# A change to a kernel

A Trainium2 kernel in Tile for eight cores. Each change is traced through the code before it is run; then its result is given, and at the end why.

## The inputs

From the reference program:

~~~python
D_MODEL = 1024
BATCH = 1
SEQ = 1024
DEPTH = 2
GRID_W = 64
CTX_LEN = 256
EPS = 1e-6
Q_BLOCK = 128
ROPE_THETA = 10000.0
F32 = jnp.float32
POOL_WINDOWS = (2, 4, 8, 16)
POOL_GROUP = D_MODEL // 8
POOL_WIDTH = POOL_GROUP * len(POOL_WINDOWS)
DIFF_HEADS = 4
DIFF_HEAD_DIM = 64
DIFF_V_DIM = 2 * DIFF_HEAD_DIM
DIFF_QK_WIDTH = DIFF_HEADS * 2 * DIFF_HEAD_DIM
DIFF_WIDTH = DIFF_HEADS * DIFF_V_DIM
AB_IN_WIDTH = POOL_WIDTH + 2 * DIFF_QK_WIDTH + DIFF_WIDTH
AB_OUT_WIDTH = POOL_WIDTH + DIFF_WIDTH
MLA_HEADS = 16
MLA_NOPE = 64
MLA_ROPE = 32
MLA_QK = MLA_NOPE + MLA_ROPE
MLA_V = 64
MLA_Q_RANK = 384
MLA_KV_RANK = 256
FFN_HIDDEN = -(-(8 * D_MODEL) // (3 * 256)) * 256
N_AB = (DEPTH + 1) // 2
N_MLA = DEPTH // 2
kernel_name = "hybrid_pool_diffattn_mla_prefix_dit"
~~~

The reference program's inputs, by name, type and shape, before any split over the cores:

~~~text
x: bfloat16 [1, 1024, 1024]
c: bfloat16 [1, 1024]
ctx: bfloat16 [1, 256, 1024]
c_ctx: bfloat16 [1024]
mod_w: bfloat16 [2, 1024, 6144]
mod_b: bfloat16 [2, 6144]
norm_mix_g: bfloat16 [2, 1024]
norm_ffn_g: bfloat16 [2, 1024]
ffn_w_gate: bfloat16 [2, 1024, 2816]
ffn_w_up: bfloat16 [2, 1024, 2816]
ffn_w_down: bfloat16 [2, 2816, 1024]
ab_w_in: bfloat16 [1, 1024, 2048]
ab_w_out: bfloat16 [1, 1024, 1024]
pool_w: bfloat16 [1, 4, 128, 128]
pool_scale: bfloat16 [1, 512]
diff_q_norm_g: bfloat16 [1, 64]
diff_k_norm_g: bfloat16 [1, 64]
diff_lam_q1: bfloat16 [1, 64]
diff_lam_k1: bfloat16 [1, 64]
diff_lam_q2: bfloat16 [1, 64]
diff_lam_k2: bfloat16 [1, 64]
diff_subln_g: bfloat16 [1, 128]
mla_w_dq: bfloat16 [1, 1024, 384]
mla_q_lat_g: bfloat16 [1, 384]
mla_w_uq: bfloat16 [1, 384, 1536]
mla_w_dkv: bfloat16 [1, 1024, 288]
mla_kv_lat_g: bfloat16 [1, 256]
mla_w_ukv: bfloat16 [1, 256, 2048]
mla_q_norm_g: bfloat16 [1, 96]
mla_k_norm_g: bfloat16 [1, 96]
mla_w_out: bfloat16 [1, 1024, 1024]
~~~

## The kernel

This version passes the check below. Parts that the changes do not touch are left out, as marked.

~~~python
import numpy as np
import concourse.bass as bass
from concourse import mybir
F32 = mybir.dt.float32
BF = mybir.dt.bfloat16
F16 = mybir.dt.float16
FR = mybir.dt.float32r
AF = mybir.ActivationFunctionType
OP = mybir.AluOpType
AX = mybir.AxisListType
ET = mybir.EngineType
DEBUG = False
DBGN = []
P = 128
EPS = 1e-6
GROUPS = [list(range(8))]
KB = 1024
def input_shard_spec():
    return {}
def _rope_tables(n_freq):
    f = (10000.0 ** (-np.arange(n_freq, dtype=np.float32) / np.float32(n_freq))).astype(np.float32)
    t = np.arange(1024)
    ang = np.concatenate([(t // 64).astype(np.float32)[:, None] * f, (t % 64).astype(np.float32)[:, None] * f], -1)
    n = 2 * n_freq
    out = np.zeros((P, 2, 10, n), np.float32)
    out[:, 0, :2] = 1.0
    out[:, 0, 2:] = np.cos(ang).reshape(8, P, n).transpose(1, 0, 2)
    out[:, 1, 2:] = np.sin(ang).reshape(8, P, n).transpose(1, 0, 2)
    return out
# ... lines 30 to 33 left out
        def full(n):
            m = np.zeros((n, n), np.float32)
            for t in range(n):
                lo, hi = max(t - w // 2, 0), min(t - w // 2 + w, n)
                m[lo:hi, t] = 1.0 / (hi - lo)
                m[t, t] -= 1.0
            return m
# ... lines 41 to 47 left out
_SZ = {F32: 4, FR: 4, BF: 2, F16: 2}
class Arena:
    def __init__(self, pool, lo, hi):
        self.pool, self.lo, self.hi, self.cur = pool, lo, hi, lo
    def t(self, shape, dt, name, bufs=1):
        n = _SZ[dt]
        for s in shape[1:]:
            n *= s
        n = (n + 31) // 32 * 32
        assert self.cur + n * bufs <= self.hi, (name, self.cur, n * bufs, self.hi)
        off = self.cur
        self.cur += n * bufs
        if bufs == 1:
            return self.pool.tile(shape, dt, name=name, tag=name, offset=off, bufs=1)
        return [self.pool.tile(shape, dt, name=f"{name}_{i}", tag=f"{name}_{i}", offset=off + i * n, bufs=1) for i in range(bufs)]
def kernel(tc, ins, outs):
    nc = tc.nc
    V, A, G, T, SY = nc.vector, nc.scalar, nc.gpsimd, nc.tensor, nc.sync
    out = outs[0]
    def dbg(name, ap):
        if DEBUG:
            d = nc.dram_tensor("dbg_" + name, list(ap.shape), ap.dtype if ap.dtype != FR else F32, kind="Internal")
            G.dma_start(out=d[tuple(slice(None) for _ in ap.shape)], in_=ap if ap.dtype != FR else ap.bitcast(F32))
            DBGN.append("dbg_" + name)
    def bc(ap, axis, n):
        u = ap.unsqueeze(axis)
        s = list(u.shape)
        s[axis] = n
        return u.to_broadcast(s)
    def allgather(pairs):
        with tc.collective(replica_groups=GROUPS, shared_outs=[d for d, _ in pairs], sems=1) as cc:
            (rv,) = cc.sems
            for d, s in pairs:
                cc.remote_dma_broadcast_einops(d, s, remote_sem=rv, repeat="R p f -> S p R f")
            cc.wait_inc(rv, 16 * len(pairs), acquire=[d for d, _ in pairs])
    def alltoall(dst, src):
        with tc.collective(replica_groups=GROUPS, shared_outs=[dst], sems=1) as cc:
            (rv,) = cc.sems
            cc.remote_dma_broadcast_einops(dst, src, remote_sem=rv, rearrange="R p S f -> S p R f")
            cc.wait_inc(rv, 16, acquire=[dst])
    def rsqrt(dst, src, scale, tmp):
        A.activation(tmp, src, AF.Ln, bias=epsc[0:src.shape[0], :], scale=scale)
        A.activation(dst, tmp, AF.Exp, scale=-0.5)
    def dep(a, b, sync=True):
        tc.add_manual_dep(a.ins, b.ins.name, mybir.DependencyInfo(
            mybir.DependencyClass.Sync if sync else mybir.DependencyClass.NoSync, mybir.DependencyReason.DATA), reason="order")
# ... lines 94 to 99 left out
    with ExitStack() as es:
        pp = es.enter_context(tc.sbuf_pool(name="pp", bufs=1))
        big = es.enter_context(tc.sbuf_pool(name="big", bufs=1))
        psp = es.enter_context(tc.psum_pool(name="psp", bufs=1))
        def bank(i, shape, dt, name):
            return psp.tile(shape, dt, name=name, tag=f"b{i}", bufs=1)
        NRING, NG = 8, 11
        RING0, WD0, LW0, C0, TOP = 0, 64 * KB, 108 * KB, 137 * KB, 196 * KB
        A.preload_act_table_set("natural_log_exp_and_others")
        ident32 = pp.tile([P, P], F32, name="ident32")
        identb = pp.tile([P, P], BF, name="identb")
        ident16 = pp.tile([P, P], F16, name="ident16")
        onesr = pp.tile([P, P], FR, name="onesr")
        epsc = pp.tile([P, 1], F32, name="epsc")
        rowsA = pp.tile([48, P], BF, name="rowsA")
        rowsB = pp.tile([96, P], BF, name="rowsB")
        SY.dma_start(out=rowsA[0:8, :], in_=ins["c"][0].rearrange("(k p) -> k p", p=P))
        A.dma_start(out=ident32[:], in_=eye_d[:, :])
        A.dma_start(out=rowsA[8:16, :], in_=ins["c_ctx"].rearrange("(k p) -> k p", p=P))
# ... lines 119 to 122 left out
        vecA = pp.tile([P, 48], F32, name="vecA")
        vecB = pp.tile([P, 96], F32, name="vecB")
        mv = pp.tile([P, 8, 4], F16, name="mv")
        modl = [pp.tile([P, 48, 2], F32, name=f"mod{l}") for l in range(2)]
        G1 = [pp.tile([P, 8, 2], F32, name=f"G1_{l}") for l in range(2)]
        G2 = [pp.tile([P, 8, 2], F32, name=f"G2_{l}") for l in range(2)]
        neglam = pp.tile([P, 1], F32, name="neglam")
        sublng = pp.tile([P, 1], F32, name="sublng")
        hT = pp.tile([P, 8, 160], F32, name="hT")
        sh1 = pp.tile([P, 8, 2], F16, name="sh1")
        shF = [pp.tile([P, 8, 2], F16, name=f"shF{l}") for l in range(2)]
        brow = pp.tile([2, 672], F16, name="brow")
        msk = pp.tile([2, 160], F32, name="msk")
        lg = pp.tile([5, P], BF, name="lg")
        def wslice(w, lo, n):
            return w[:, bass.ds(lo, n)].rearrange("(k p) f -> p k f", p=P)
# ... lines 139 to 161 left out
        def load_x(i):
            src = ins["ctx"][0] if i == 0 else ins["x"][0, (i - 1) * 256:i * 256]
            return SY.dma_start(out=xt[i][:], in_=src.rearrange("(t p) f -> p t f", p=P))
# ... lines 165 to 210 left out
        PQ = l0.t([P, 10, 320], F32, "PQ")
        qkn = l0.t([P, 10, 2, 65], F32, "qkn")
        UD = l0.t([P, 10, 2, 64], F16, "UD")
        VA = l0.t([P, 10, 129], F16, "VA")
        QT = l0.t([P, 1280], FR, "QT")
        KT = l0.t([P, 1280], FR, "KT")
# ... lines 217 to 225 left out
        def mod_mms(pm, wm, parts):
            for hf in range(2):
                for q in range(8 * parts):
                    k, hl = q // parts, q % parts
                    T.matmul(pm[:, hf * 2:hf * 2 + 2], wm[:, k, hf * 128:(hf + 1) * 128], mv[:, k, hl * 2:hl * 2 + 2],
                             start=(q == 0), stop=(q == 8 * parts - 1))
        def x_tile(t, eng):
            xti = xt[t // 2][:, t % 2, :]
            pt = bank(2 + t % 2, [P, 8, 128], BF, f"ptx{t}")
            for k in range(8):
                T.transpose(out=pt[:, k, :], in_=xti[:, k * 128:(k + 1) * 128], identity=identb[:])
            if eng is A:
                A.activation(xT[:, :, t * 128:(t + 1) * 128], pt[:], AF.Copy)
            else:
                V.tensor_copy(xT[:, :, t * 128:(t + 1) * 128], pt[:])
        def rope_tab(i, hf):
            sl = slice(hf * 32, hf * 32 + 32)
            so = slice(32 - hf * 32, 64 - hf * 32)
            G.tensor_tensor(tC[:, :, i, sl], rope0[:, 0], bc(growf[:, i, sl], 1, 10), OP.mult)
            G.tensor_tensor(tS[:, :, i, sl], rope0[:, 1], bc((ngrow if hf == 0 else growf)[:, i, so], 1, 10), OP.mult)
        def proj_tile(t):
            v = 1 if t < 2 else 0
            pj = bank(4 + t % 2, [P, 512], F32, f"pj{t}")
            for k in range(8):
                T.matmul(pj[:, 0:320], xT[:, k, t * 128:(t + 1) * 128], wp[v][:, k, :], start=(k == 0), stop=(k == 7))
            rs = rsx[:, t:t + 1] if t < 2 else mr0[:, t - 2, 4:5]
            V.scalar_tensor_tensor(PQ[:, t], pj[:, 0:320], rs, shW[:, v], op0=OP.mult, op1=OP.add)
# ... lines 253 to 266 left out
        def tr_pair(g, n):
            pt = bank(6 + n % 2, [P, 2, 2, 128], F32, f"ptq{g}")
            for b in range(2):
                for i in range(2):
                    T.transpose(out=pt[0:65, b, i, :], in_=qkn[:, 2 * g + i, b, :], identity=ident32[:])
            A.activation(KT[0:65, g * 256:(g + 1) * 256], pt[0:65, 1].rearrange("p a b -> p (a b)"), AF.Copy)
            A.activation(QT[0:65, g * 256:(g + 1) * 256], pt[0:65, 0].rearrange("p a b -> p (a b)"), AF.Copy)
# ... lines 274 to 395 left out
        PT_ = wdA.t([P, 10, 256], F16, "PT", bufs=2)
# ... lines 397 to 400 left out
        def gated(d):
            if gate[0] is not None:
                dep(d, gate[0])
            return d
# ... lines 405 to 407 left out
        def load_gu(l, c):
            o = RING0 + (c % NRING) * 8 * KB
            g_ = big.tile([P, 8, 256], BF, name=f"wg{l}_{c}", tag=f"wg{l}_{c}", offset=o, bufs=1)
            u_ = big.tile([P, 8, 256], BF, name=f"wu{l}_{c}", tag=f"wu{l}_{c}", offset=o + 4 * KB, bufs=1)
            gated(SY.dma_start(out=g_[:], in_=ins["ffn_w_gate"][l, :, c * 256:(c + 1) * 256].rearrange("(k p) f -> p k f", p=P)))
            gated(SY.dma_start(out=u_[:], in_=ins["ffn_w_up"][l, :, c * 256:(c + 1) * 256].rearrange("(k p) f -> p k f", p=P)))
            wg_t[l, c], wu_t[l, c] = g_, u_
# ... lines 415 to 447 left out
        for b in range(5):
            dst = modl[0][:, 16 + 16 * b:32 + 16 * b, :] if b < 2 else modl[1][:, 16 * (b - 2):16 * (b - 1), :]
            G.tensor_copy(dst.rearrange("p (r h) v -> p r (h v)", h=2), mrx[:, :, 4 * b:4 * b + 4])
        G.tensor_tensor(modl[0][:, 16:48, :], modl[0][:, 16:48, :], bc(vecB[:, 16:48], 2, 2), OP.add)
        G.tensor_tensor(modl[1][:], modl[1][:], bc(vecB[:, 48:96], 2, 2), OP.add)
        V.scalar_tensor_tensor(G2[0][:], modl[0][:, 32:40, :], 1.0, bc(vecA[:, 32:40], 2, 2), op0=OP.add, op1=OP.mult)
        V.scalar_tensor_tensor(G1[1][:], modl[1][:, 8:16, :], 1.0, bc(vecA[:, 24:32], 2, 2), op0=OP.add, op1=OP.mult)
        V.scalar_tensor_tensor(G2[1][:], modl[1][:, 32:40, :], 1.0, bc(vecA[:, 40:48], 2, 2), op0=OP.add, op1=OP.mult)
        V.tensor_copy(sh1[:], modl[1][:, 0:8, :])
        for l in range(2):
# ... lines 458 to 463 left out
        def nk(u):
            return 2 if u == 0 else 10
        def max_pieces(n):
            u = units[n]
            out_ = []
            for qi in range(2):
# ... lines 470 to 472 left out
                for c in range(nch):
                    def f(qi=qi, t=t, c=c, nch=nch):
                        w = min(512, w_all - c * 512)
                        sn = bank(sncnt[0] % 3, [P, 512], F32, f"sn{sncnt[0]}")
                        sncnt[0] += 1
                        T.matmul(sn[:, 0:w], QT[:, t * 128:(t + 1) * 128], KT[:, c * 512:c * 512 + w], start=True, stop=True)
                        mxt = mx_[(2 * n + qi) % 3]
                        V.reduce_max(mxt[:, c:c + 1], sn[:, 0:w], axis=AX.X)
                        if c == nch - 1:
                            V.reduce_max(mn_[n % 3][:, qi, 64:65], mxt[:, 0:nch], axis=AX.X, negate=True)
                    out_.append(f)
            return out_
        def max_tr(n):
            u = units[n]
            pm = bank(6, [P, 2, 128], F32, f"pmn{n}")
            for qi in range(2):
                T.transpose(out=pm[0:65, qi, :], in_=mn_[n % 3][:, qi, :], identity=ident32[:])
            A.activation(QT[64:65, u * 256:(u + 1) * 256], pm[64:65].rearrange("p a b -> p (a b)"), AF.Copy)
        def st_group(n, g):
            u = units[n]
            st = bank(3 + stcnt[0] % 2, [P, 2, 256], F32, f"st{stcnt[0]}")
            stcnt[0] += 1
            for j in range(2):
                i = 2 * g + j
                T.matmul(st[:, j, :], KT[:, i * 128:(i + 1) * 128], QT[:, u * 256:(u + 1) * 256], start=True, stop=True)
            A.activation(PT_[n % 2][:, 2 * g:2 * g + 2, :], st[:], AF.Exp)
        def pv_pieces(n):
            u = units[n]
            po = bank(5, [P, 2, 256], F32, f"po{n}")
            out_ = []
            for qi in range(2):
                for i in range(nk(u)):
                    def f(qi=qi, i=i):
                        T.matmul(po[:, qi, 0:129], PT_[n % 2][:, i, qi * 128:(qi + 1) * 128], VA[:, i, :], start=(i == 0), stop=(i == nk(u) - 1))
                    out_.append(f)
            def fin():
                V.reciprocal(rc_[n % 2][:].unsqueeze(2), po[:, :, 128:129])
                V.tensor_tensor(on_[n % 2][:], po[:, :, 0:128], bc(rc_[n % 2][:], 2, 128), OP.mult)
            def tr():
                pt = bank(7, [P, 2, 128], F16, f"pto{n}")
                for qi in range(2):
                    T.transpose(out=pt[:, qi, :], in_=on_[n % 2][:, qi, :], identity=ident16[:])
                if u == 0:
                    A.activation(osend[:, :, 128:160], pt[:].rearrange("p t (s f) -> p (t s) f", s=4), AF.Copy)
                else:
                    A.activation(osend[:, 2 * u - 2:2 * u, 0:128], pt[:], AF.Copy)
            return out_, fin, tr
        pw_ = {}
        def wo_mm(ms, ks):
            for m in ms:
                if m // 3 not in pw_:
                    pw_[m // 3] = bank((6, 5, 7)[m // 3], [P, 3, 160], F32, f"pwo{m // 3}")
            for k in ks:
                for m in ms:
                    T.matmul(pw_[m // 3][:, m % 3, :], wo[:, k, m * 128:(m + 1) * 128], mix[:, k, :], start=(k == 0 and m % 3 == 0),
                             stop=(k == 7), skip_group_check=True)
        def own_tokens():
            ptx = bank(0, [P, 8, 128], BF, "ptxo")
            for k in range(8):
                T.transpose(out=ptx[:, k, :], in_=xo[:, k * 128:(k + 1) * 128], identity=identb[:])
            V.tensor_copy(xTo[:, :, 0:128], ptx[:])
            ptc = bank(1, [P, 8, 128], BF, "ptco")
            for k in range(8):
                T.transpose(out=ptc[:, k, 0:32], in_=co[:, k * 128:(k + 1) * 128], identity=identb[0:32, 0:32])
            V.tensor_copy(xTo[:, :, 128:160], ptc[:, :, 0:32])
        fb = {}
        def ffn_bias(l, br, bk):
            nv = 2 if l == 0 else 1
            pb = bank(bk, [2, 2, 256], F32, f"pfb{l}")
            for i, w_ in enumerate((wg_t[l, 0], wu_t[l, 0])):
                for k in range(8):
                    T.matmul(pb[0:nv, i, :], shF[l][:, k, 0:nv], w_[:, k, :], start=(k == 0), stop=(k == 7))
            A.activation(br[:], pb[0:nv].rearrange("v a b -> v (a b)"), AF.Copy)
            fb[l] = br
        def l1_bias0():
            pb = bank(2, [2, 512], F32, "pb0")
            for k in range(8):
                T.matmul(pb[:, 0:288], sh1[:, k, :], wdkv[:, k, :], start=(k == 0), stop=(k == 7))
            V.tensor_copy(brow[:, 0:288], pb[:, 0:288])
        def l1_bias1():
            pb2 = bank(7, [2, 512], F32, "pb1")
            for k in range(8):
                T.matmul(pb2[:, 0:384], sh1[:, k, :], wdq[:, k, :], start=(k == 0), stop=(k == 7))
            V.tensor_copy(brow[:, 288:672], pb2[:, 0:384])
        def warm(n, bk, nm):
            pj = bank(bk, [P, 4, 128], F32, "warm" + nm)
            for _ in range(n):
                T.matmul(pj[:], ident16[:], bc(ident16[:], 1, 4), start=True, stop=True)
        def ffn_tiles(l, NT, ar):
            t = {}
            t["fT"] = ar.t([P, 8, NT], F16, f"fT{l}")
            t["hid"] = ar.t([P, 22, NT], F16, f"hid{l}")
            t["br"] = ar.t([2 if l == 0 else 1, 512], F16, f"br{l}")
            return t
        wd_t = {}
        stt = {}
        def load_wd(l, b):
            w_ = big.tile([P, 22, 256], BF, name=f"wd{l}_{b}", tag=f"wd{l}_{b}", offset=WD0 + b * 11 * KB, bufs=1)
            for q in range(2):
                gated(SY.dma_start(out=w_[:, q * 11:(q + 1) * 11], in_=ins["ffn_w_down"][l, q * 1408:(q + 1) * 1408, b * 256:(b + 1) * 256].rearrange("(k p) f -> p k f", p=P)))
            wd_t[l, b] = w_
        def ffn(l, NT, ar, tt, residual, filler, started, after_gu, pre_block, after_block):
            nv = 2 if NT > 128 else 1
            Gv, mod = G2[l], modl[l]
            fT, hid = tt["fT"], tt["hid"]
            hsq = ar.t([P, 8, NT], FR, f"hsqf{l}")
            hg = ar.t([P, 8, NT], F32, f"hgf{l}")
            hGf = ar.t([P, 8, NT], F16, f"hGf{l}")
            rs = ar.t([P, NT], F32, f"rsf{l}")
# ... lines 582 to 589 left out
            def gu_banks(c):
                pgu[c] = (bank(1 + c % 2, [P, 2, NT], F32, f"pg{l}_{c}"), bank(3 + c % 2, [P, 2, NT], F32, f"pu{l}_{c}"))
            ORD = [0, 3, 6, 1, 4, 7, 2, 5]
            def gu_k(c, k, src, fin):
                for w_, p_ in zip((wg_t[l, c], wu_t[l, c]), pgu[c]):
                    for i in range(2):
                        T.matmul(p_[:, i, :], w_[:, k, i * 128:(i + 1) * 128], src[:, k, :], start=(k == ORD[0] and i == 0), stop=(fin and k == ORD[7]),
                                 skip_group_check=True)
            def first(k):
                if k == ORD[0]:
                    gu_banks(0)
                T.matmul(pss[:, 0:NT], onesr[:], hsq[:, k], start=(k == ORD[0]), stop=(k == ORD[7]))
                gu_k(0, k, hGf, False)
            LAG = 3
            for n, m in enumerate(ORD):
                residual(m)
                A.activation(hsq[:, m], hT[:, m, 0:NT], AF.Square)
                if n % 2:
                    A.activation(hGf[:, m, 0:128], hT[:, m, 0:128], AF.Copy, scale=Gv[:, m, 0:1])
                else:
                    V.tensor_scalar(hGf[:, m, 0:128], hT[:, m, 0:128], Gv[:, m, 0:1], None, op0=OP.mult)
                if NT > 128:
                    G.tensor_scalar(hGf[:, m, 128:NT], hT[:, m, 128:NT], Gv[:, m, 1:2], None, op0=OP.mult)
                if n >= LAG:
                    first(ORD[n - LAG])
            for k in ORD[8 - LAG:]:
                first(k)
            filler()
            A.activation(ln[:], pss[:, 0:NT], AF.Ln, bias=epsc[:], scale=1.0 / 1024)
            if nv == 2:
                A.activation(stf[:], ln[0:2, :], AF.Exp, scale=0.5)
                V.tensor_tensor(st2[:], stf[:], msk[:], OP.mult)
            else:
                A.activation(st2[:], ln[0:1, :], AF.Exp, scale=0.5)
            A.activation(rs[:], ln[:], AF.Exp, scale=-0.5)
            for gi in range(2):
                for i in range(2):
                    o = gi * 256 + i * 128
                    T.matmul(pgu[0][gi][:, i, :], fb[l][:, o:o + 128], st2[:], start=False, stop=True, skip_group_check=True)
            for n, k in enumerate(ORD):
                V.tensor_tensor(hg[:, k], hT[:, k, 0:NT], rs[:], OP.mult)
                if n % 2:
                    A.activation(fT[:, k, 0:128], hg[:, k, 0:128], AF.Identity, scale=Gv[:, k, 0:1], bias=mod[:, 24 + k, 0:1])
                else:
                    V.tensor_scalar(fT[:, k, 0:128], hg[:, k, 0:128], Gv[:, k, 0:1], mod[:, 24 + k, 0:1], op0=OP.mult, op1=OP.add)
                if NT > 128:
                    G.tensor_scalar(fT[:, k, 128:NT], hg[:, k, 128:NT], Gv[:, k, 1:2], mod[:, 24 + k, 1:2], op0=OP.mult, op1=OP.add)
            for i in range(2):
                V.tensor_tensor(tgu[i][:], pgu[0][i][:], bc(rs[:], 1, 2), OP.mult)
            for c in range(NG):
                if c == 0:
                    g_in, u_in = tgu
                    started()
                else:
                    gu_banks(c)
                    g_in, u_in = pgu[c]
                    if c == 1:
                        for k in ORD:
                            gu_k(c, k, fT, True)
                    else:
                        for w_, p_ in ((wg_t[l, c], g_in), (wu_t[l, c], u_in)):
                            for i in range(2):
                                for k in range(8):
                                    T.matmul(p_[:, i, :], w_[:, k, i * 128:(i + 1) * 128], fT[:, k, :], start=(k == 0), stop=(k == 7))
                if c < 3:
                    load_gu(l, NRING + c)
                elif c < 7 and l == 0:
                    load_wd(l, c - 3)
                sg, gu = sg_[c % 2], gu_[c % 2]
                A.activation(sg[:], g_in[:], AF.Exp, scale=-1.0)
                A.activation(sg[:], sg[:], AF.Ln, bias=1.0)
                A.activation(sg[:], sg[:], AF.Exp, scale=-1.0)
                V.tensor_tensor(gu[:], g_in[:], sg[:], OP.mult)
                V.tensor_tensor(hid[:, 2 * c:2 * c + 2], gu[:], u_in[:], OP.mult)
            after_gu()
            wd = [wd_t[l, b] for b in range(4)]
            for b in range(4):
                pds = [bank(5 + i, [P, NT], F32, f"pd{l}_{b}_{i}") for i in range(2)]
                for i in range(2):
                    m = 2 * b + i
                    for j in range(22):
                        T.matmul(pds[i][:], wd[b][:, j, i * 128:(i + 1) * 128], hid[:, j, :], start=(j == 0), stop=(j == 21))
                    stt[m] = V.scalar_tensor_tensor(hT[:, m, 0:128], pds[i][:, 0:128], modl[l][:, 40 + m, 0:1], hT[:, m, 0:128], op0=OP.mult, op1=OP.add)
                    if NT > 128:
                        V.scalar_tensor_tensor(hT[:, m, 128:NT], pds[i][:, 128:NT], modl[l][:, 40 + m, 1:2], hT[:, m, 128:NT], op0=OP.mult, op1=OP.add)
# ... lines 675 to 679 left out
        def l1_loads():
# ... lines 681 to 690 left out
            wo1 = st1["wo1"] = big.tile([P, 8, 1024], BF, name="wo1", tag="wo1", offset=LW0, bufs=1)
# ... lines 692 to 722 left out
        def l1_lat():
            lgT, wukf, wuqf = st1["lgT"], st1["wukf"], st1["wuqf"]
            plg = bank(7, [P, 512], BF, "plg")
            T.transpose(out=plg[:, 0:5], in_=lg[:, :], identity=identb[0:5, 0:5])
            V.tensor_copy(lgT[:], plg[:, 0:5])
            for i in range(2):
                G.tensor_scalar(st1["wukf"][:, i], wukv[:, i], lgT[:, i:i + 1], None, op0=OP.mult)
            for i in range(3):
                G.tensor_scalar(st1["wuqf"][:, i], wuq[:, i], lgT[:, 2 + i:3 + i], None, op0=OP.mult)
        def l1_down_banks():
            st1["pss"] = bank(0, [P, 512], F32, "pss1")
            st1["pc"] = bank(1, [P, 2, 160], F32, "pc")
            st1["pkr"] = bank(2, [P, 512], F32, "pkr")
            st1["pq"] = bank(3, [P, 3, 128], F32, "pq")
        def l1_scale(ar, m):
            hG, hsq = st1["hG"], st1["hsq1"][m]
            V.tensor_scalar(hG[:, m, 0:128], hT[:, m, 0:128], G1[1][:, m, 0:1], None, op0=OP.mult)
            V.tensor_scalar(hG[:, m, 128:160], hT[:, m, 128:160], G1[1][:, m, 1:2], None, op0=OP.mult)
            A.activation(hsq[:], hT[:, m], AF.Square)
        def l1_down(ar, m):
            hG, hsq = st1["hG"], st1["hsq1"][m]
            if m == 0:
                l1_down_banks()
            T.matmul(st1["pss"][:, 0:160], onesr[:], hsq[:], start=(m == 0), stop=(m == 7))
            for i in range(2):
                T.matmul(st1["pc"][:, i, :], wdkv[:, m, i * 128:(i + 1) * 128], hG[:, m, :], start=(m == 0 and i == 0), stop=False, skip_group_check=True)
            T.matmul(st1["pkr"][0:32, 0:160], wdkv[:, m, 256:288], hG[:, m, :], start=(m == 0), stop=False, skip_group_check=True)
            for i in range(3):
                T.matmul(st1["pq"][:, i, :], wdq[:, m, i * 128:(i + 1) * 128], hG[:, m, 0:128], start=(m == 0 and i == 0), stop=False, skip_group_check=True)
        def after_attn0():
# ... lines 753 to 760 left out
            for g in range(2):
# ... lines 762 to 764 left out
                pss = bank(3 + g, [P, 512], F32, f"psso{g}")
                T.matmul(pss[:, 0:320], onesr[:], osq[:, s].rearrange("p a b -> p (a b)"), start=True, stop=True)
                rsqrt(ors[:, s].rearrange("p a b -> p (a b)"), pss[:, 0:320], 1.0 / 128, oln[:, s].rearrange("p a b -> p (a b)"))
                V.scalar_tensor_tensor(mix[:, 4 + 2 * g:6 + 2 * g, :], oc[:, s], sublng[:, 0:1], ors[:, s], op0=OP.mult, op1=OP.mult)
            ffn_bias(0, f0t["br"], 1)
            def res(m):
                wo_mm([m], range(4, 8))
                p_ = pw_[m // 3][:, m % 3, :]
                V.scalar_tensor_tensor(hT[:, m, 0:128], p_[:, 0:128], modl[0][:, 16 + m, 0:1], xTo[:, m, 0:128], op0=OP.mult, op1=OP.add)
                V.scalar_tensor_tensor(hT[:, m, 128:160], p_[:, 128:160], modl[0][:, 16 + m, 1:2], xTo[:, m, 128:160], op0=OP.mult, op1=OP.add)
            ffn(0, 160, ar0, f0t, res, lambda: (l1_bias0(), l1_bias1()), l1_loads, l1_lat, l1_scale, l1_down)
        NU = len(units)
        with tc.manual_schedule(engines={ET.PE, ET.Pool}):
# ... lines 778 to 781 left out
            max_tr(0)
            prev = ptr = None
            for n in range(NU):
                mp = max_pieces(n + 2) if n + 2 < NU else []
                pv, fin, tr = prev if prev else ([], None, None)
                ng = nk(units[n]) // 2
                for g in range(ng):
                    st_group(n, g)
                    last = g == ng - 1
                    if g == 0 and n + 1 < NU:
                        max_tr(n + 1)
                    if g == 0 and ptr:
                        ptr()
                    for _ in range(len(pv) if last else min(5, len(pv))):
                        pv.pop(0)()
                    if fin and not pv:
                        fin()
                        fin = None
                    for _ in range(len(mp) if last else min(1 if g == 0 else 2, len(mp))):
                        mp.pop(0)()
                ptr = tr
                prev = pv_pieces(n)
# ... lines 804 to 823 left out
        cown = ca.t([P, 2, 160], F16, "cown")
        qown = ca.t([P, 3, 128], F16, "qown")
        csq = ca.t([P, 2, 160], FR, "csq")
        qsq = ca.t([P, 3, 128], FR, "qsq")
        crs = ca.t([P, 160], F32, "crs")
        cln = ca.t([P, 160], F32, "cln")
        qrs = ca.t([P, 128], F32, "qrs")
        qln = ca.t([P, 128], F32, "qln")
        pss, pc, pkr, pq = st1["pss"], st1["pc"], st1["pkr"], st1["pq"]
        with tc.manual_schedule(engines={ET.PE}):
            A.activation(lnh[:], pss[:, 0:160], AF.Ln, bias=epsc[:], scale=1.0 / 1024)
            A.activation(std_[:], lnh[0:2, :], AF.Exp, scale=0.5)
            V.tensor_tensor(std2[:], std_[:], msk[:], OP.mult)
            A.activation(evar[:], lnh[:], AF.Exp)
            A.activation(rsk0[:], lnh[0:32, :], AF.Exp, scale=-0.5)
            V.tensor_scalar(evar[:], evar[:], EPS, None, op0=OP.mult)
            for i in range(2):
                T.matmul(pc[:, i, :], brow[:, i * 128:(i + 1) * 128], std2[:], start=False, stop=True, skip_group_check=True)
            T.matmul(pkr[0:32, 0:160], brow[:, 256:288], std2[:], start=False, stop=True, skip_group_check=True)
            for i in range(3):
                T.matmul(pq[:, i, :], brow[:, 288 + i * 128:416 + i * 128], std2[:, 0:128], start=False, stop=True, skip_group_check=True)
            A.activation(csq[:], pc[:], AF.Square)
            pcs = bank(4, [P, 512], F32, "pcs")
            for i in range(2):
                T.matmul(pcs[:, 0:160], onesr[:], csq[:, i], start=(i == 0), stop=(i == 1))
            V.tensor_tensor(krown[:], pkr[0:32, 0:160], rsk0[:], OP.mult)
            V.scalar_tensor_tensor(cln[:], pcs[:, 0:160], 1.0 / 256, evar[:], op0=OP.mult, op1=OP.add)
            A.activation(cln[:], cln[:], AF.Ln)
            A.activation(crs[:], cln[:], AF.Exp, scale=-0.5)
            V.tensor_tensor(cown[:], pc[:], bc(crs[:], 1, 2), OP.mult)
            call = cb.t([P, 8, 320], F16, "call")
            krall = cb.t([32, 8, 160], F16, "krall")
            qall = cb.t([P, 8, 384], F16, "qall")
            KN = cb.t([P, 10, 2, 97], F16, "KN")
            QN = cb.t([P, 8, 2, 97], F16, "QN")
            VA1 = kv.t([P, 10, 2, 65], F16, "VA1")
            KT1 = kv.t([P, 2, 1280], F16, "KT1")
            QT1 = kv.t([P, 2, 1024], F16, "QT1")
            mn1 = cq.t([P, 2, 97], F16, "mn1", bufs=3)
            G.memset(KN[:, :, :, 96:97], 1.0)
            G.memset(QN[:, :, :, 96:97], 0.0)
            G.memset(VA1[:, :, :, 64:65], 1.0)
            for m_ in mn1:
                G.memset(m_[:, :, 0:96], 0.0)
            G.memset(KT1[96:128], 0.0)
            G.memset(QT1[96:128], 0.0)
            A.activation(qsq[:], pq[:], AF.Square)
            pqs = bank(5, [P, 512], F32, "pqs")
            for i in range(3):
                T.matmul(pqs[:, 0:128], onesr[:], qsq[:, i], start=(i == 0), stop=(i == 2))
            V.scalar_tensor_tensor(qln[:], pqs[:, 0:128], 1.0 / 384, evar[:, 0:128], op0=OP.mult, op1=OP.add)
            A.activation(qln[:], qln[:], AF.Ln)
            A.activation(qrs[:], qln[:], AF.Exp, scale=-0.5)
            V.tensor_tensor(qown[:], pq[:], bc(qrs[:], 1, 3), OP.mult)
            with tc.collective(replica_groups=GROUPS, shared_outs=[call[:], krall[:], qall[:]], sems=2) as cc:
                r0, r1 = cc.sems
                cc.remote_dma_broadcast_einops(call[:], cown[:].rearrange("p a b -> p (a b)"), remote_sem=r0, repeat="R p f -> S p R f")
                cc.remote_dma_broadcast_einops(krall[:], krown[:], remote_sem=r0, repeat="R p f -> S p R f")
                cc.remote_dma_broadcast_einops(qall[:], qown[:].rearrange("p a b -> p (a b)"), remote_sem=r1, repeat="R p f -> S p R f")
                cc.wait_inc(r0, 32, acquire=[call[:], krall[:]])
                cc.wait_inc(r1, 16, acquire=[qall[:]])
        dbg("call", call[:])
        dbg("qall", qall[:])
        wukf, wuqf, gcol, tCq, tSq, tCk, tSk = (st1[n] for n in ("wukf", "wuqf", "gcol", "tCq", "tSq", "tCk", "tSk"))
        cv = call[:].rearrange("p r (i f) -> p r i f", i=2)
        cctx = ca.t([P, 2, 8, 32], F16, "cctx")
        krctx = ca.t([32, 8, 32], F16, "krctx")
        def ctile(t, c):
            if t < 2:
                return cctx[:, c].rearrange("p r f -> p (r f)")[:, t * 128:(t + 1) * 128]
            return cv[:, t - 2, c, 0:128]
        def krtile(t):
            if t < 2:
                return krctx[:].rearrange("p r f -> p (r f)")[:, t * 128:(t + 1) * 128]
            return krall[:, t - 2, 0:128]
        krt = ca.t([P, 10, 32], F32, "krt")
        krs = ca.t([P, 10, 32], F32, "krs")
        ssr = ca.t([P, 10], F32, "ssr")
        kr1 = ca.t([P, 10, 32], F32, "kr1")
        kr2 = ca.t([P, 10, 32], F32, "kr2")
        ssk = ca.t([P, 10, 2], F32, "ssk")
        lnk = ca.t([P, 10, 2], F32, "lnk")
        ksq_ = ca.t([P, 2, 2, 64], F32, "ksq", bufs=3)
        qs2_ = cq.t([P, 2, 2, 96], F32, "qs2", bufs=2)
        qr_ = cq.t([P, 2, 2, 32], F32, "qr", bufs=2)
        qt_ = cq.t([P, 2, 2, 2, 32], F32, "qt", bufs=2)
        ssQ = cq.t([P, 8, 2], F32, "ssQ")
        lnQ = cq.t([P, 8, 2], F32, "lnQ")
        pkv, ptk, pq4, ptq = {}, {}, {}, {}
        def k_mm(g, n):
            pk = bank(n, [P, 2, 256], F32, f"pk{g}")
            for i in range(2):
                t = 2 * g + i
                for c in range(2):
                    T.matmul(pk[:, i, :], ctile(t, c), wukf[:, c, :], start=(c == 0), stop=(c == 1))
            pkv[g] = pk[:].rearrange("p t (h d) -> p t h d", h=2)
        def k_sq(g, n):
            A.activation(ksq_[n % 3][:], pkv[g][:, :, :, 0:64], AF.Square)
            V.reduce_sum(ssk[:, 2 * g:2 * g + 2], ksq_[n % 3][:], axis=AX.X)
        def k_va(g):
            A.activation(VA1[:, 2 * g:2 * g + 2, :, 0:64], pkv[g][:, :, :, 64:128], AF.Copy)
        def k_n(g):
            s = slice(2 * g, 2 * g + 2)
            V.tensor_tensor(KN[:, s, :, 0:64], pkv[g][:, :, :, 0:64], bc(ssk[:, s], 3, 64), OP.mult)
        def k_tr(g, n):
            ptk[g] = bank(6 + n % 2, [P, 4, 128], F16, f"ptk{g}")
            for i in range(2):
                for h in range(2):
                    T.transpose(out=ptk[g][0:97, h * 2 + i, :], in_=KN[:, 2 * g + i, h, :], identity=ident16[:])
        def k_ev(g, eng):
            dst, src = KT1[0:97, :, g * 256:(g + 1) * 256], ptk[g][0:97].rearrange("p (h t) f -> p h (t f)", h=2)
            if eng is V:
                V.tensor_scalar(dst, src, gcol[:, 0:1], None, op0=OP.mult)
            else:
                A.activation(dst, src, AF.Copy, scale=gcol[:, 0:1])
        qv = qall[:].rearrange("p r (i f) -> p r i f", i=3)
        def q_mm(g, bk):
            pq2 = bank(bk, [P, 2, 256], F32, f"pq2{g}")
            for i in range(2):
                for c in range(3):
                    T.matmul(pq2[:, i, 0:192], qv[:, 2 * g + i, c, :], wuqf[:, c, :], start=(c == 0), stop=(c == 2))
            pq4[g] = pq2[:, :, 0:192].rearrange("p t (h d) -> p t h d", h=2)
        def q_sq(g):
            s = slice(2 * g, 2 * g + 2)
            qs2, qr, qt = qs2_[g % 2], qr_[g % 2], qt_[g % 2]
            A.activation(qr[:], pq4[g][:, :, :, 64:96], AF.Copy)
            qg = A.activation(qs2[:], pq4[g], AF.Square)
            st1.setdefault("qgate", qg)
            G.tensor_tensor(qt[:, 0], qr[:], bc(tCq[:, s], 2, 2), OP.mult)
            G.tensor_tensor(qt[:, 1, :, :, 0:16], qr[:, :, :, 16:32], bc(tSq[:, s, 0:16], 2, 2), OP.mult)
            G.tensor_tensor(qt[:, 1, :, :, 16:32], qr[:, :, :, 0:16], bc(tSq[:, s, 16:32], 2, 2), OP.mult)
            G.tensor_tensor(qt[:, 0], qt[:, 0], qt[:, 1], OP.add)
        def q_red(g):
            s = slice(2 * g, 2 * g + 2)
            V.reduce_sum(ssQ[:, s], qs2_[g % 2][:], axis=AX.X)
            rsqrt(ssQ[:, s], ssQ[:, s], 1.0 / 96, lnQ[:, s])
        def q_n(g):
            s = slice(2 * g, 2 * g + 2)
            V.tensor_tensor(QN[:, s, :, 0:64], pq4[g][:, :, :, 0:64], bc(ssQ[:, s], 3, 64), OP.mult)
            V.tensor_tensor(QN[:, s, :, 64:96], qt_[g % 2][:, 0], bc(ssQ[:, s], 3, 32), OP.mult)
        def q_tr(g):
            pt = bank(6, [P, 4, 128], F16, f"ptq1{g}")
            for i in range(2):
                for h in range(2):
                    T.transpose(out=pt[0:97, h * 2 + i, :], in_=QN[:, 2 * g + i, h, :], identity=ident16[:])
            A.activation(QT1[0:97, :, g * 256:(g + 1) * 256], pt[0:97].rearrange("p (h t) f -> p h (t f)", h=2), AF.Copy)
        def q_rest(g):
            q_mm(g, 7)
            q_sq(g)
            q_red(g)
            q_n(g)
        with tc.manual_schedule(engines={ET.PE, ET.Activation, ET.DVE, ET.Pool}):
            warm(10, 7, "k")
            A.activation(krctx[:], krall[:, :, 128:160], AF.Copy)
            V.tensor_copy(cctx[:], cv[:, :, :, 128:160].rearrange("p r i f -> p i r f"))
            pk2 = bank(5, [P, 10, 32], F32, "pk2")
            k_mm(1, 0)
            for t in [2, 3, 4, 5, 6, 7, 8, 9, 0, 1]:
                T.matmul(pk2[:, t, :], krtile(t), ident16[0:32, 0:32], start=True, stop=True)
            k_mm(2, 1)
            k_mm(3, 2)
            k_mm(4, 3)
            k_mm(0, 4)
            k_sq(1, 0)
            A.activation(krs[:], pk2[:], AF.Square)
            A.activation(krt[:], pk2[:], AF.Copy)
            V.reduce_sum(ssr[:], krs[:], axis=AX.X)
            k_sq(2, 1)
            k_va(1)
            k_sq(3, 2)
            k_sq(4, 0)
            k_sq(0, 1)
            V.tensor_tensor(ssk[:], ssk[:], bc(ssr[:], 2, 2), OP.add)
            rsqrt(ssk[:], ssk[:], 1.0 / 96, lnk[:])
            G.tensor_tensor(kr2[:, :, 0:16], krt[:, :, 16:32], tSk[:, :, 0:16], OP.mult)
            G.tensor_tensor(kr2[:, :, 16:32], krt[:, :, 0:16], tSk[:, :, 16:32], OP.mult)
            V.tensor_tensor(kr1[:], krt[:], tCk[:], OP.mult)
            G.tensor_tensor(kr1[:], kr1[:], kr2[:], OP.add)
            for h in range(2):
                G.tensor_tensor(KN[:, :, h, 64:96], kr1[:], bc(ssk[:, :, h], 2, 32), OP.mult)
            k_va(2)
            order = (1, 2, 3, 4, 0)
            for g in order:
                k_n(g)
            q_mm(0, 0)
            q_sq(0)
            for n, g in enumerate(order):
                k_tr(g, n)
                if n == 2:
                    q_red(0)
                    q_n(0)
                k_ev(g, V if n in (1, 4) else A)
                if n < 3:
                    k_va((3, 4, 0)[n])
            q_tr(0)
        gate[0] = st1["qgate"]
        for c in range(NRING):
            load_gu(1, c)
        for b in range(4):
            load_wd(1, b)
        dbg("KT1", KT1[:])
        dbg("QT1", QT1[:])
        dbg("VA1", VA1[:])
        at = Arena(big, C0, C0 + 20 * KB)
        osend1 = at.t([P, 8, 128], F16, "osend1")
        orecv1 = at.t([P, 8, 128], F16, "orecv1")
        PT1 = at.t([P, 10, 2, 128], F16, "PT1", bufs=2)
        mx1 = at.t([P, 2, 3], F32, "mx1", bufs=3)
        on1 = at.t([P, 2, 64], F16, "on1", bufs=2)
        rc1 = at.t([P, 2], F32, "rc1", bufs=2)
        cnt = [0, 0]
        def mx_pieces(t):
            out_ = []
            for h in range(2):
                for c in range(2):
                    def f(h=h, c=c):
                        sn = bank(cnt[0] % 3, [P, 512], F32, f"s1n{cnt[0]}")
                        cnt[0] += 1
                        T.matmul(sn[:], QT1[:, h, t * 128:(t + 1) * 128], KT1[:, h, c * 512:(c + 1) * 512], start=True, stop=True)
                        V.reduce_max(mx1[t % 3][:, h, c:c + 1], sn[:], axis=AX.X)
                    out_.append(f)
            def f2():
                sn = bank(cnt[0] % 3, [P, 2, 256], F32, f"s1n{cnt[0]}")
                cnt[0] += 1
                for h in range(2):
                    T.matmul(sn[:, h, :], QT1[:, h, t * 128:(t + 1) * 128], KT1[:, h, 1024:1280], start=True, stop=True)
                V.reduce_max(mx1[t % 3][:, :, 2:3], sn[:], axis=AX.X)
                V.reduce_max(mn1[t % 3][:, :, 96:97], mx1[t % 3][:], axis=AX.X, negate=True)
            out_.append(f2)
            return out_
        def mx_tr(t):
            pm = bank(6, [P, 2, 128], F16, f"p1mn{t}")
            for h in range(2):
                T.transpose(out=pm[0:97, h, :], in_=mn1[t % 3][:, h, :], identity=ident16[:])
            A.activation(QT1[96:97, :, t * 128:(t + 1) * 128], pm[96:97], AF.Copy)
        def st1_group(t, g):
            st = bank(3 + cnt[1] % 2, [P, 2, 2, 128], F32, f"s1t{cnt[1]}")
            cnt[1] += 1
            for j in range(2):
                for h in range(2):
                    i = 2 * g + j
                    T.matmul(st[:, j, h, :], KT1[:, h, i * 128:(i + 1) * 128], QT1[:, h, t * 128:(t + 1) * 128], start=True, stop=True)
            A.activation(PT1[t % 2][:, 2 * g:2 * g + 2], st[:], AF.Exp)
        def pv1_pieces(t):
            po = bank(5, [P, 2, 256], F32, f"p1o{t}")
            out_ = []
            for h in range(2):
                for i in range(10):
                    def f(h=h, i=i):
                        T.matmul(po[:, h, 0:65], PT1[t % 2][:, i, h, :], VA1[:, i, h, :], start=(i == 0), stop=(i == 9))
                    out_.append(f)
            def fin():
                V.reciprocal(rc1[t % 2][:].unsqueeze(2), po[:, :, 64:65])
                V.tensor_tensor(on1[t % 2][:], po[:, :, 0:64], bc(rc1[t % 2][:], 2, 64), OP.mult)
            def tr():
                pt = bank(7, [P, 128], F16, f"p1to{t}")
                T.transpose(out=pt[:], in_=on1[t % 2][:].rearrange("p h d -> p (h d)"), identity=ident16[:])
                A.activation(osend1[:, t, :], pt[:], AF.Copy)
            return out_, fin, tr
        fo = {}
        def finish_block(ar, m):
            gi, h = m // 2, m % 2
            if h == 0:
                fo[gi] = (bank(7 if gi % 2 else 0, [P, 256], F32, f"pfo{gi}"), ar.t([P, 256], BF, f"fo{gi}"), ar.t([P, 8, 256], BF, f"fr{gi}"))
            po, f_, fr = fo[gi]
            hs = slice(h * 128, h * 128 + 128)
            T.transpose(out=po[:, hs], in_=hT[:, m, 0:128], identity=ident32[:])
            if gi == 3:
                A.activation(f_[:, hs], po[:, hs], AF.Copy)
            elif h == 1:
                A.activation(f_[:], po[:], AF.Copy)
            if h == 1:
                allgather([(fr[:], f_[:])])
            if m == 4:
                dep(store(0), stt[4])
            elif h == 1 and m > 1:
                store(gi)
        def store(g):
            return SY.dma_start(out=out[0, :, g * 256:g * 256 + 256].rearrange("(r p) f -> p r f", p=P), in_=fo[g][2][:])
        def after_attn1():
            ar1 = Arena(big, C0 + 4 * KB, TOP)
            f1t = ffn_tiles(1, 128, ar1)
            ffn_bias(1, f1t["br"], 1)
            warm(2, 2, "a")
            def res(m):
                p_ = bank((6, 5, 7)[m // 3], [P, 128], F32, f"pw1{m}")
                for k in range(8):
                    T.matmul(p_[:], st1["wo1"][:, k, m * 128:(m + 1) * 128], orecv1[:, k, :], start=(k == 0), stop=(k == 7))
                V.scalar_tensor_tensor(hT[:, m, 0:128], p_[:], modl[1][:, 16 + m, 0:1], hT[:, m, 0:128], op0=OP.mult, op1=OP.add)
            ffn(1, 128, ar1, f1t, res, lambda: warm(6, 7, "b"), lambda: None, lambda: None, lambda ar, m: None, finish_block)
        with tc.manual_schedule(engines={ET.PE}):
            for f in mx_pieces(0):
                f()
            q_rest(1)
            for f in mx_pieces(1):
                f()
            q_tr(1)
            mx_tr(0)
            prev = ptr = None
            for t in range(8):
                mp = mx_pieces(t + 2) if t + 2 < 8 else []
                pv, fin, tr = prev if prev else ([], None, None)
                for g in range(5):
                    st1_group(t, g)
                    if t < 2 and g == 1:
                        q_rest(t + 2)
                    if t < 2 and g == 4:
                        q_tr(t + 2)
                    if g == 0 and t + 1 < 8:
                        mx_tr(t + 1)
                    if g == 0 and ptr:
                        ptr()
                    for _ in range(min(5, len(pv))):
                        pv.pop(0)()
                    if fin and not pv:
                        fin()
                        fin = None
                    if mp:
                        mp.pop(0)()
                ptr = tr
                prev = pv1_pieces(t)
            pv, fin, tr = prev
            ptr()
            for f in pv:
                f()
            fin()
            tr()
            alltoall(orecv1[:], osend1[:])
            after_attn1()
        dbg("orecv1", orecv1[:])
~~~

## The check

Each version is built for the chip and then run in the instruction-level simulator with its race detector on. The run must end, and the outputs must be finite and agree with the reference within bounds. A version can fail by a data race, a semaphore race, a deadlock, NaN or inf, wrong values, a read of memory that it has not written, or a refusal by the build. The simulator fills memory that was never written with NaN and refuses most reads of bytes that still belong to an earlier tile. Tile gives a tile its slot at its first write; tiles of one tag take their slots in the order in which the code first writes them, while other ready work may be reordered; a deadlock over slots is found when the kernel is built.

## Change 1, to the kernel above

~~~diff
--- before.py
+++ after.py
@@ -554,10 +554,12 @@
             for k in range(8):
                 T.matmul(pb2[:, 0:384], sh1[:, k, :], wdq[:, k, :], start=(k == 0), stop=(k == 7))
             V.tensor_copy(brow[:, 288:672], pb2[:, 0:384])
-        def warm(n, bk, nm):
+        def warm(n, bk, nm, after=None):
             pj = bank(bk, [P, 4, 128], F32, "warm" + nm)
-            for _ in range(n):
-                T.matmul(pj[:], ident16[:], bc(ident16[:], 1, 4), start=True, stop=True)
+            for i in range(n):
+                w_ = T.matmul(pj[:], ident16[:], bc(ident16[:], 1, 4), start=True, stop=True)
+                if after is not None and i == 0:
+                    dep(w_, after)
         def ffn_tiles(l, NT, ar):
             t = {}
             t["fT"] = ar.t([P, 8, NT], F16, f"fT{l}")
@@ -874,7 +876,8 @@
             V.scalar_tensor_tensor(qln[:], pqs[:, 0:128], 1.0 / 384, evar[:, 0:128], op0=OP.mult, op1=OP.add)
             A.activation(qln[:], qln[:], AF.Ln)
             A.activation(qrs[:], qln[:], AF.Exp, scale=-0.5)
-            V.tensor_tensor(qown[:], pq[:], bc(qrs[:], 1, 3), OP.mult)
+            qo = V.tensor_tensor(qown[:], pq[:], bc(qrs[:], 1, 3), OP.mult)
+            warm(6, 6, "j")
             with tc.collective(replica_groups=GROUPS, shared_outs=[call[:], krall[:], qall[:]], sems=2) as cc:
                 r0, r1 = cc.sems
                 cc.remote_dma_broadcast_einops(call[:], cown[:].rearrange("p a b -> p (a b)"), remote_sem=r0, repeat="R p f -> S p R f")
@@ -926,7 +929,7 @@
             s = slice(2 * g, 2 * g + 2)
             V.tensor_tensor(KN[:, s, :, 0:64], pkv[g][:, :, :, 0:64], bc(ssk[:, s], 3, 64), OP.mult)
         def k_tr(g, n):
-            ptk[g] = bank(6 + n % 2, [P, 4, 128], F16, f"ptk{g}")
+            ptk[g] = bank(6 - n % 2, [P, 4, 128], F16, f"ptk{g}")
             for i in range(2):
                 for h in range(2):
                     T.transpose(out=ptk[g][0:97, h * 2 + i, :], in_=KN[:, 2 * g + i, h, :], identity=ident16[:])
@@ -973,7 +976,7 @@
             q_red(g)
             q_n(g)
         with tc.manual_schedule(engines={ET.PE, ET.Activation, ET.DVE, ET.Pool}):
-            warm(10, 7, "k")
+            warm(9, 4, "k", qo)
             A.activation(krctx[:], krall[:, :, 128:160], AF.Copy)
             V.tensor_copy(cctx[:], cv[:, :, :, 128:160].rearrange("p r i f -> p i r f"))
             pk2 = bank(5, [P, 10, 32], F32, "pk2")
@@ -984,38 +987,44 @@
             k_mm(3, 2)
             k_mm(4, 3)
             k_mm(0, 4)
+            q_mm(0, 7)
+            warm(5, 6, "l")
             k_sq(1, 0)
             A.activation(krs[:], pk2[:], AF.Square)
             A.activation(krt[:], pk2[:], AF.Copy)
             V.reduce_sum(ssr[:], krs[:], axis=AX.X)
+            G.tensor_tensor(kr2[:, :, 0:16], krt[:, :, 16:32], tSk[:, :, 0:16], OP.mult)
+            G.tensor_tensor(kr2[:, :, 16:32], krt[:, :, 0:16], tSk[:, :, 16:32], OP.mult)
             k_sq(2, 1)
-            k_va(1)
+            V.tensor_tensor(kr1[:], krt[:], tCk[:], OP.mult)
             k_sq(3, 2)
+            V.tensor_tensor(kr1[:], kr1[:], kr2[:], OP.add)
             k_sq(4, 0)
             k_sq(0, 1)
             V.tensor_tensor(ssk[:], ssk[:], bc(ssr[:], 2, 2), OP.add)
+            q_sq(0)
             rsqrt(ssk[:], ssk[:], 1.0 / 96, lnk[:])
-            G.tensor_tensor(kr2[:, :, 0:16], krt[:, :, 16:32], tSk[:, :, 0:16], OP.mult)
-            G.tensor_tensor(kr2[:, :, 16:32], krt[:, :, 0:16], tSk[:, :, 16:32], OP.mult)
-            V.tensor_tensor(kr1[:], krt[:], tCk[:], OP.mult)
-            G.tensor_tensor(kr1[:], kr1[:], kr2[:], OP.add)
-            for h in range(2):
-                G.tensor_tensor(KN[:, :, h, 64:96], kr1[:], bc(ssk[:, :, h], 2, 32), OP.mult)
-            k_va(2)
+            q_red(0)
+            G.tensor_tensor(KN[:, :, 0, 64:96], kr1[:], bc(ssk[:, :, 0], 2, 32), OP.mult)
+            k_n(1)
+            V.tensor_tensor(KN[:, :, 1, 64:96], kr1[:], bc(ssk[:, :, 1], 2, 32), OP.mult)
             order = (1, 2, 3, 4, 0)
-            for g in order:
+            for g in order[1:]:
                 k_n(g)
-            q_mm(0, 0)
-            q_sq(0)
+                if g == 3:
+                    q_n(0)
+            k_va(1)
             for n, g in enumerate(order):
                 k_tr(g, n)
                 if n == 2:
-                    q_red(0)
-                    q_n(0)
+                    warm(1, 0, "m")
+                    q_tr(0)
                 k_ev(g, V if n in (1, 4) else A)
-                if n < 3:
-                    k_va((3, 4, 0)[n])
-            q_tr(0)
+                if n in (0, 1):
+                    k_va((2, 3)[n])
+                warm(1, 0, f"n{n}")
+            k_va(4)
+            k_va(0)
         gate[0] = st1["qgate"]
         for c in range(NRING):
             load_gu(1, c)
@@ -1074,7 +1083,8 @@
                     out_.append(f)
             def fin():
                 V.reciprocal(rc1[t % 2][:].unsqueeze(2), po[:, :, 64:65])
-                V.tensor_tensor(on1[t % 2][:], po[:, :, 0:64], bc(rc1[t % 2][:], 2, 64), OP.mult)
+                for h in range(2):
+                    A.activation(on1[t % 2][:, h], po[:, h, 0:64], AF.Copy, scale=rc1[t % 2][:, h:h + 1])
             def tr():
                 pt = bank(7, [P, 128], F16, f"p1to{t}")
                 T.transpose(out=pt[:], in_=on1[t % 2][:].rearrange("p h d -> p (h d)"), identity=ident16[:])
@@ -1112,16 +1122,18 @@
                 V.scalar_tensor_tensor(hT[:, m, 0:128], p_[:], modl[1][:, 16 + m, 0:1], hT[:, m, 0:128], op0=OP.mult, op1=OP.add)
             ffn(1, 128, ar1, f1t, res, lambda: warm(6, 7, "b"), lambda: None, lambda: None, lambda ar, m: None, finish_block)
         with tc.manual_schedule(engines={ET.PE}):
-            for f in mx_pieces(0):
+            for n, f in enumerate(mx_pieces(0)):
                 f()
+                if n < 3:
+                    warm(1, 3, f"o{n}")
             q_rest(1)
-            for f in mx_pieces(1):
-                f()
+            mx_tr(0)
             q_tr(1)
-            mx_tr(0)
             prev = ptr = None
             for t in range(8):
                 mp = mx_pieces(t + 2) if t + 2 < 8 else []
+                if t == 0:
+                    mp = mx_pieces(1) + mp
                 pv, fin, tr = prev if prev else ([], None, None)
                 for g in range(5):
                     st1_group(t, g)
@@ -1129,8 +1141,10 @@
                         q_rest(t + 2)
                     if t < 2 and g == 4:
                         q_tr(t + 2)
-                    if g == 0 and t + 1 < 8:
+                    if g == (3 if t == 0 else 0) and t + 1 < 8:
                         mx_tr(t + 1)
+                    if t == 0 and mp:
+                        mp.pop(0)()
                     if g == 0 and ptr:
                         ptr()
                     for _ in range(min(5, len(pv))):
~~~

### Trace

1. Hunks in the diff's order.
 - `warm` gains `after`; its first matmul may get `dep(w_, after)`.
 - `qo` names the DVE write of `qown`. `warm(6, 6, "j")` is added on bank 6 before the collective.
 - `k_tr` moves from banks 6/7 to banks 6/5 (`6 - n % 2`).
 - `warm(10, 7, "k")` becomes `warm(9, 4, "k", qo)`.
 - In the block scheduled by hand: `q_mm(0, 0)` becomes an earlier `q_mm(0, 7)`, and `warm(5, 6, "l")` is added. The `kr1`/`kr2` work, `q_sq(0)`, `q_red(0)`, `q_n(0)` and the `k_va` calls move. One `KN` rope half and the `kr1` add go to DVE. `q_tr(0)` (bank 6) moves into the loop at n == 2, and `warm(1, 0, ...)` fills bank 0.
 - `fin` uses two ScalarE copies with a `[P,1]` scale instead of one DVE product.
 - The layer 1 attention prologue: `warm(1, 3, ...)`, an earlier `mx_tr(0)`, and `mx_pieces(1)` folded into t == 0.

2. `warm` with `after`. `dep(a, b)` has the same shape as `gated`, where `dep(d, gate[0])` makes the load `d` follow the gate. So the first matmul follows `qo`, which is issued earlier on DVE and needs only `pq` and `qrs`. No edge leads back from `qo` to this matmul. `w_` is assigned on each trip before use, and `qo` is a local of the same function. Closed by the order of `qo = V.tensor_tensor(...)` before the call.

3. Banks of the new fillers. "j" on bank 6 follows layer 0 uses of b6; it has no reader, so it frees after its own matmuls. "k" on bank 4 follows `pcs`, whose reader is `V.scalar_tensor_tensor(cln[:], pcs[:, 0:160], ...)`, issued before. `k_mm(0, 4)` then takes bank 4 after "k". "l" on bank 6 follows "j". Each has its last access issued before the next tile's first write, so these close. The matmul operand `ident16` is the one already used, and [P, 4, 128] in F32 is 2 KiB, one bank.

4. `q_mm(0, 7)`. It reads `qall` and `wuqf`; both exist by then. Bank 7 has no further "k" filler. Its readers are `q_sq(0)` (`qr`, `qs2`) and the first line of `q_n(0)`, all before the tile loop, and the next user of bank 7 is `q_rest(1)`. Closed.

5. K rope reorder. `krt` is written by the ScalarE copy, then read by the two GpSimd products into `kr2` and by the DVE product into `kr1`. The DVE add reads both after their issue. `ssk` is summed with `ssr`, then `rsqrt` on ScalarE; `q_sq(0)` sits between them and writes only `qr`, `qs2`, `qt`. The GpSimd write covers `KN[:, :, 0, 64:96]` and the DVE write `KN[:, :, 1, 64:96]`; together with `k_n` and the memset of column 96 every column 0..96 is written before `k_tr`. All operands lie in SBUF for GpSimd. `q_n(0)` runs after `g == 3`, and `q_red(0)` has issued its `rsqrt` before. No cycle appears here: DVE `k_n(1)` waits for ScalarE `rsqrt`, which waits for the DVE add already issued.

6. `k_va(1)` now precedes the loop, so `pk1` in bank 0 has all its readers (`k_sq(1)`, `k_n(1)`, `k_va(1)`) issued before `warm(1, 0, "n0")`. Bank 0 is free for every filler in the loop.

7. The tile loop, by hand. `order = (1, 2, 3, 4, 0)`, banks `6 - n % 2`.
 - n = 0: `k_tr(1, 0)` on bank 6, then `k_ev(1, A)`; `k_va(2)`; filler on bank 0. Bank 6 frees after `k_ev(1)`.
 - n = 1: `k_tr(2, 1)` on bank 5. The earlier tile there is `pk2`, whose readers `krs` and `krt` are issued. Then `k_ev(2, V)`.
 - n = 2: `k_tr(3, 2)` on bank 6 writes `ptk3`. Then `warm(1, 0, "m")`, then `q_tr(0)`, and only then `k_ev(3, A)`.

8. Suspicion at n = 2: does `q_tr(0)` need bank 6 while `ptk3` is still to be read? `q_tr` begins with `pt = bank(6, [P, 4, 128], F16, f"ptq1{g}")`, and `bank` uses `tag=f"b{i}", bufs=1`. So `ptq10` and `ptk3` share the single slot of tag b6. `ptk3` is first written by the transposes of `k_tr(3, 2)`, so it holds the slot. Its reader is `A.activation(dst, src, AF.Copy, scale=gcol[:, 0:1])` from `k_ev(3, A)`, and the slot comes free only after that reader.

9. Could the order be turned so that `k_ev(3)` goes first? The block is `with tc.manual_schedule(engines={ET.PE, ET.Activation, ET.DVE, ET.Pool})`, so PE and ScalarE keep the order written. On ScalarE, `q_tr(0)` emits `A.activation(QT1[0:97, :, g * 256:...], pt[0:97]...)` before the copy of `k_ev(3, A)`; `V if n in (1, 4) else A` gives A for n = 2. The Trainium skill's PSUM page also says that the ScalarE queue is strict FIFO, so a waiting ScalarE instruction is not overtaken by a later one.

10. The chain is then closed:
 - the PE transposes of `q_tr(0)` wait for the slot of b6;
 - the slot waits for ScalarE `k_ev(3)`, the reader of `ptk3`;
 - `k_ev(3)` stands behind the `QT1` evacuation on ScalarE;
 - that evacuation reads `pt`, which those PE transposes write.
 This is a cycle on every schedule. In the version before, `q_tr(0)` stood after the loop, where `k_ev(0)` had already been issued for bank 6; the removed position carried that order. Had the tile of n = 2 lain in bank 5 the cycle would not exist, but `6 - 2 % 2` is 6.

11. `fin`. ScalarE may read PSUM, the scale `rc1[t % 2][:, h:h + 1]` is a [P, 1] F32 operand written by the reciprocal before it, and both halves of `on1` are written before `tr`. Closed.

12. Attention prologue. `mx_pieces(0)` has five pieces; fillers follow the first three on bank 3, whose old tile `pk4` has its last reader `k_va(4)` issued before. `mx_tr(0)` writes `QT1[96:97, :, 0:128]` after all pieces of t = 0, while `q_tr(1)` writes columns 256..511, so neither overwrites the other. At t = 0, `mp` has 5 + 5 pieces and two leave per g: g = 0 takes 1-2, g = 1 takes 3-4, g = 2 takes 5-6. `mx_tr(1)` comes at g = 3, after the fifth piece wrote `mn1[1]`. At g = 4 pieces 9 and 10 go, so `mx_pieces(2)` is whole before `mx_tr(2)` at t = 1, g = 0. Columns of t = 2 come from `q_tr(1)`, issued before the loop. `mx1` and `mn1` hold three slots for t = 0, 1, 2. Closed.

13. Weighing. The fillers, the moved rope work, `fin` and the prologue all close. The one fault is the wait cycle at n == 2 between `q_tr(0)` and `k_ev(3, A)` over the only slot of b6, certain from printed lines. A deadlock over slots is found when the kernel is built, so nothing later is reached. The forecast is that the build reports a deadlock.

Verdict before the run: it deadlocks (chance of passing: 3 in 100).

### Result

The version deadlocked.

~~~text
concourse.bass_interp.DeadlockException: Deadlock detected!
Tile ptq10_2473 (needed by I-2474, InstMatmult from kernel.py::971) is waiting for a slot of tag 'b6' of pool 'psp' (bufs=1); all of that tag's slots are held by ptk3_2466.
Tile wd1_2_2539 (needed by I-2540, InstDMACopy from kernel.py::574) is waiting for a slot of tag 'wd1_2' (without tag= or offset=, a tile's tag is its name) of pool 'big' (bufs=1); live tiles on the bytes of that tag's free slots: qall_2285.
Tile wd1_3_2542 (needed by I-2543, InstDMACopy from kernel.py::574) is waiting for a slot of tag 'wd1_3' (without tag= or offset=, a tile's tag is its name) of pool 'big' (bufs=1); live tiles on the bytes of that tag's free slots: KN_2286, QN_2287, qall_2285.
Tile wg1_8_3472 (needed by I-3474, InstDMACopy from kernel.py::412) is waiting for a slot of tag 'wg1_8' (without tag= or offset=, a tile's tag is its name) of pool 'big' (bufs=1); live tiles on the bytes of that tag's free slots: wg1_0_2501.
Tile wu1_8_3473 (needed by I-3475, InstDMACopy from kernel.py::413) is waiting for a slot of tag 'wu1_8' (without tag= or offset=, a tile's tag is its name) of pool 'big' (bufs=1); live tiles on the bytes of that tag's free slots: wu1_0_2502.
Tile wg1_9_3515 (needed by I-3517, InstDMACopy from kernel.py::412) is waiting for a slot of tag 'wg1_9' (without tag= or offset=, a tile's tag is its name) of pool 'big' (bufs=1); live tiles on the bytes of that tag's free slots: wg1_1_2505.
Tile wu1_9_3516 (needed by I-3518, InstDMACopy from kernel.py::413) is waiting for a slot of tag 'wu1_9' (without tag= or offset=, a tile's tag is its name) of pool 'big' (bufs=1); live tiles on the bytes of that tag's free slots: wu1_1_2506.
Tile wg1_10_3558 (needed by I-3560, InstDMACopy from kernel.py::412) is waiting for a slot of tag 'wg1_10' (without tag= or offset=, a tile's tag is its name) of pool 'big' (bufs=1); live tiles on the bytes of that tag's free slots: wg1_2_2509.
[cut]
~~~

## Trying a fix

Step 10 found this cycle: `ptq10` is the tile of `q_tr(0)` waiting for tag `b6`, and its holder `ptk3` is the tile whose ScalarE reader `k_ev(3, A)` stands behind it. The printed `wd1_*`, `wg1_*` and `wu1_*` waits are for later loads; the list is cut.

~~~diff
--- before.py
+++ after.py
@@ -1019,6 +1019,7 @@
                 if n == 2:
                     warm(1, 0, "m")
+                k_ev(g, V if n in (1, 4) else A)
+                if n == 2:
                     q_tr(0)
-                k_ev(g, V if n in (1, 4) else A)
                 if n in (0, 1):
                     k_va((2, 3)[n])
~~~

With `k_ev(3, A)` written first, ScalarE frees `ptk3`, the transposes fill `ptq10`, and its evacuation frees b6 for `k_tr(0, 4)`. `k_tr(4, 3)` uses b5. The move adds no tile or bytes. The other fillers use banks whose earlier readers are issued already, and the ten pieces at t = 0 fit. What remains is a fault in left-out lines or a race that the build failure hid; this risk is small. Chance of passing: 89 in 100.

The patched version passed the check.

The run confirms that the reordered loop passes the check with the other hunks in place; the patched version was not run on a chip. The patch cures the fault. It keeps `q_tr(0)` in the loop and filler "m" where it was, and gives up only the evacuation of `ptq10` ahead of that of `ptk3`. The trip n = 1 or n = 3, whose `k_tr` uses bank 5, would also have held `q_tr(0)`. No run tested the other hunks alone.

## Why change 1 failed

The deciding rule comes from the code: each bank tag has one slot, and `tc.manual_schedule` keeps the written order on PE and Activation. On an engine whose order is kept, a tile's last reader therefore must not stand behind an instruction that waits, itself or through another engine, for the next tile of that tag. Before the change, `q_tr(0)` stood after the loop, behind every `k_ev`, and that position protected the slot.

On a chip. The build stops while the instructions are being ordered, so no program exists and nothing reaches a chip.

The trace in hindsight. The forecast of a deadlock was right. Steps 8 to 10 decided it, and they hold. The failing build left open the doubts closed in steps 11 and 12, because it stopped earlier. The patched version keeps those hunks and passes as a whole, which fits those steps but tests none of them alone. The trace named no second fault, and none appeared.

To carry over. When a tile's producer and evacuation are moved inside a loop with fixed engine order, evaluate the loop's bank expression at that trip and check that no reader of the tile holding the same single-slot tag stands, on its own engine, behind an instruction that waits for the new tile. Writing the old tile's last reader before the new tile's first write is enough.
